# A change to a kernel

A Trainium2 kernel in raw Bass. Each change is traced through the code before it is run; then its result is given, and at the end why.

## The inputs

From the reference program:

~~~python
D_MODEL = 1024
BATCH = 1
SEQ = 256
DEPTH = 2
N_META = 16
D_FF = 2816
NORM_EPS = 1e-6
RET_HEADS = 4
RET_DK = 128
RET_DV = 128
RET_CHUNK = 128
GDN_HEADS = 4
GDN_DK = 128
GDN_DV = 128
GDN_CONV = 4
GDN_CHUNK = 64
GDN_QKV = 2 * GDN_HEADS * GDN_DK + GDN_HEADS * GDN_DV
SWA_HEADS = 8
SWA_KV_HEADS = 2
SWA_DH = 64
SWA_WINDOW = 128
SB_HEADS = 8
SB_DH = 64
ATT_BLOCK = 128
AB_WIDTHS = (RET_HEADS * RET_DK, RET_HEADS * RET_DK, RET_HEADS * RET_DV, RET_HEADS * RET_DV,
             GDN_QKV, GDN_HEADS * GDN_DV, GDN_HEADS, GDN_HEADS)
AB_IN = 2 * RET_HEADS * RET_DK + 2 * RET_HEADS * RET_DV + GDN_QKV + GDN_HEADS * GDN_DV + 2 * GDN_HEADS
AB_OUT = RET_HEADS * RET_DV + GDN_HEADS * GDN_DV
CD_WIDTHS = (SWA_HEADS * SWA_DH, SWA_KV_HEADS * SWA_DH, SWA_KV_HEADS * SWA_DH,
             SB_HEADS * SB_DH, SB_HEADS * SB_DH, SB_HEADS * SB_DH)
CD_IN = SWA_HEADS * SWA_DH + 2 * SWA_KV_HEADS * SWA_DH + 3 * SB_HEADS * SB_DH
_drawn_inputs = setup_inputs
def setup_inputs(seed: int = 0) -> dict:
    key = jax.random.key(seed)
    ks = jax.random.split(key, 16)
    f32 = jnp.float32
    n_even = (DEPTH + 1) // 2
    n_odd = DEPTH // 2
    def dense(k, shape, fan_in):
        return jax.random.normal(k, shape, f32) * fan_in ** -0.5
    x = jax.random.normal(ks[0], (BATCH, SEQ, D_MODEL), f32)
    meta_tokens = jax.random.normal(ks[1], (N_META, D_MODEL), f32)
    norm_gains = 1.0 + 0.01 * jax.random.normal(ks[2], (DEPTH, 6, D_MODEL), f32)
    ffn_w_gate = dense(ks[3], (DEPTH, 2, D_MODEL, D_FF), D_MODEL)
    ffn_w_up = dense(ks[4], (DEPTH, 2, D_MODEL, D_FF), D_MODEL)
    ffn_w_down = dense(ks[5], (DEPTH, 2, D_FF, D_MODEL), D_FF)
    ab_w_in = dense(ks[6], (n_even, D_MODEL, AB_IN), D_MODEL)
    ab_conv_w = dense(ks[7], (n_even, GDN_CONV, GDN_QKV), GDN_CONV)
    ab_a_log = jnp.log(jax.random.uniform(ks[8], (n_even, GDN_HEADS), f32, 1.0, 16.0))
    dt = jnp.exp(jax.random.uniform(ks[9], (n_even, GDN_HEADS), f32, math.log(1e-3), math.log(1e-1)))
    ab_dt_bias = dt + jnp.log(-jnp.expm1(-dt))
    ab_out_norm = 1.0 + 0.01 * jax.random.normal(ks[10], (n_even, GDN_DV), f32)
    ab_w_out = dense(ks[11], (n_even, AB_OUT, D_MODEL), AB_OUT)
    cd_w_in = dense(ks[12], (n_odd, D_MODEL, CD_IN), D_MODEL)
    cd_sinks = jax.random.normal(ks[13], (n_odd, SWA_HEADS), f32)
    cd_w_out = dense(ks[14], (n_odd, CD_OUT, D_MODEL), CD_OUT)
    return {"x": x, "meta_tokens": meta_tokens, "norm_gains": norm_gains,
            "ffn_w_gate": ffn_w_gate, "ffn_w_up": ffn_w_up, "ffn_w_down": ffn_w_down,
            "ab_w_in": ab_w_in, "ab_conv_w": ab_conv_w, "ab_a_log": ab_a_log, "ab_dt_bias": ab_dt_bias,
            "ab_out_norm": ab_out_norm, "ab_w_out": ab_w_out,
            "cd_w_in": cd_w_in, "cd_sinks": cd_sinks, "cd_w_out": cd_w_out}
def setup_inputs(seed=0):
    import zlib
    import numpy as np
    out = dict(_drawn_inputs(seed))
    spreads = {}
    factors = {'ab_out_norm': 8.0, 'cd_sinks': 8.0}
    for name, (base, spread) in spreads.items():
        noise = np.random.default_rng([zlib.crc32(name.encode()), seed]).standard_normal(out[name].shape)
        drawn = base * np.exp(spread * noise) if base else spread * noise
        out[name] = __import__('jax').numpy.asarray(drawn.astype(out[name].dtype))
    for name, factor in factors.items():
        out[name] = (out[name] * factor).astype(out[name].dtype)
    return out
~~~

## The kernel

This version passes the check below. Parts that the changes do not touch are left out, as marked.

~~~python
from contextlib import ExitStack
import concourse.bass as bass
from concourse import mybir
import numpy as np
F32 = mybir.dt.float32
F32R = mybir.dt.float32r
ALU = mybir.AluOpType
ACT = mybir.ActivationFunctionType
AX = mybir.AxisListType
P = 128
N_META = 16
SEQ = 256
T = N_META + SEQ
D = 1024
KD = D // P
FF = 2816
KF = FF // P
EPS = 1e-6
CB = 256
RAW = KD * CB
NR = 6
NW = 4
NPAIR = FF // CB
NBLK = D // CB
# ... lines 25 to 30 stand in the diff
EXP_SET = "natural_log_exp_and_others"
SILU_SET = "silu_and_others"
AB_IN = 4104
CD_IN = 2304
AB_CHUNKS = AB_IN // CB
CD_CHUNKS = CD_IN // CB
SUBLAYERS = [("ffn", 0), ("ab", 0), ("ffn", 0), ("ffn", 1), ("cd", 1), ("ffn", 1)]
SIZES = {"ffn": 2 * NPAIR + NDOWN, "ab": AB_CHUNKS + NBLK, "cd": CD_CHUNKS + NBLK}
# ... lines 39 to 49 left out
AB_ROT, AB_V = range(0, 4), range(4, 6)
HS, DH = 8, 64
# ... lines 52 to 55 left out
CD_ORDER = [3, 5, 4, 6, 2, 0, 1, 7, 8]
# ... lines 57 to 87 left out
class Steps:
    def __init__(self, engine, sem):
        self.engine, self.sem, self.n = engine, sem, 0
    def done(self, ins):
        ins.then_inc(self.sem, 1)
        self.n += 1
        self.engine.wait_ge(self.sem, self.n)
def build(nc, a, c, out):
    ctx = ExitStack()
    place = [nc.sbuf_base + (-nc.sbuf_base) % 64]
    def at(name, shape, dtype, where):
        return nc.alloc_sbuf_tensor_at(name, shape, dtype, offset=where)
# ... lines 100 to 106 left out
    def sem(name):
        return ctx.enter_context(nc.semaphore(name))
    with ctx:
        ring = place[0]
        raw = sb("raw", [NR, RAW])
        w_lo = at("w_lo", [P, NR, RAW], F32R, ring)
        w_hi = sb("w_hi", [NW, RAW], F32R)
        hT = sb("hT", [KD, T])
        yT = sb("yT", [KD, T])
# ... lines 116 to 120 left out
        ident = sb("ident", [P])
# ... lines 122 to 127 left out
        w_ba = sb("w_ba", [KD, 2 * HG])
# ... lines 129 to 134 left out
        y_sq = at("y_sq", [P, 2, 2, T], F32, scratch)
        h_sq = sb("h_sq", [KD // 2, 2, T])
        arena = place[0]
        hid_hi = at("hid_hi", [P, KF, T], F32R, arena)
# ... lines 139 to 147 stand in the diff
        gv = sb("gv", [HG, TP])
        gz = sb("gz", [HG, T])
        ba = sb("ba", [3, 2 * HG])
        beta9 = sb("beta9", [9])
# ... lines 152 to 195 left out
        before = sb("before", [SBW])
# ... lines 197 to 208 left out
        ps = ctx.enter_context(nc.psum_tensor("ps", [P, 8, BANK], F32))
# ... lines 210 to 216 left out
        s_raw = [sem(f"raw_loaded_{i}") for i in range(NR)]
        s_hi = sem("hi_split")
        s_lo = sem("lo_split")
        s_used = sem("chunk_used")
        s_silu = sem("silu_ready")
        s_hid = sem("hidden_ready")
        s_prod = sem("hidden_product_ready")
# ... lines 224 to 230 left out
        s_h = sem("h_group_ready")
        s_hsq = sem("h_squared")
        s_hadd = sem("h_squares_added")
        s_hsum = sem("h_squares_summed")
        s_pool = sem("pool_step")
        s_rstd = sem("rstd_ready")
        s_uhi = sem("u_hi_ready")
# ... lines 238 to 246 stand in the diff
        s_tab = sem("ab_tables_loaded")
        s_pads = sem("ab_pads_zeroed")
        s_wba = sem("ba_weights_scaled")
        s_ba = sem("ba_projected")
# ... lines 251 to 354 left out
        def over(col, shape):
            return col.unsqueeze(2).to_broadcast(shape)
        def mask(n, count):
            return masks[:, n:n + 1, :].to_broadcast([P, count, P])
        subs, n, f = [], 0, 0
        for kind, layer in SUBLAYERS:
            subs.append((kind, n, layer, f))
            n += SIZES[kind]
            f += kind == "ffn"
        n_chunks = n
# ... lines 365 to 370 stand in the diff
                    return KD
        def gain(layer, s, m):
            g = (layer * 6 + s) * KD + m
            return gains[:, g:g + 1]
        def norm_of(k):
            return 2 * (k % 3)
        def sum_bank(kind):
            return {"ffn": 3, "ab": 6, "cd": 7}[kind]
        def tokens(k):
            return slice(N_META if k == len(subs) - 1 else 0, T)
        def out_tokens(k):
            return slice(N_META if k >= len(subs) - 2 else 0, T)
        def rstd_two(slot, tok=slice(0, T)):
            return rstd[:, slot:slot + 1, tok].to_broadcast([P, 2, tok.stop - tok.start])
        def two(b, tok=slice(0, T)):
# ... lines 386 to 388 left out
        ffn_tokens = [tokens(k) for k, (kind, _, _, _) in enumerate(subs) if kind == "ffn"]
        def block_at(kind, i):
            return {"ffn": (0, 1, 2, 3), "ab": (2, 3, 0, 1), "cd": (0, 2, 1, 3)}[kind][i]
        XB = 2
        @block.sync
        def _(sp):
            sp.dma_start(ident[:, :], c["c_ident"]).then_inc(s_const, 16)
            sp.dma_start(x_tok[:, 0, :], a["x"][0, 0:P, :]).then_inc(s_in, 16)
            sp.dma_start(x_tok[:, 1, :], a["x"][0, P:2 * P, :]).then_inc(s_in, 16)
# ... lines 398 to 407 stand in the diff
                    wg = a["ffn_w_gate"][layer, f % 2].rearrange("(k p) c -> p k c", p=P)
                    wu = a["ffn_w_up"][layer, f % 2].rearrange("(k p) c -> p k c", p=P)
                    wd = a["ffn_w_down"][layer, f % 2].rearrange("(k p) c -> p k c", p=P)
                    for j in range(NPAIR - 1):
                        load(b + 2 * j, wg[:, :, j * CB:(j + 1) * CB])
                        load(b + 2 * j + 1, wu[:, :, j * CB:(j + 1) * CB])
                    if k == 0:
                        for dst, src in ((masks[:, :, :], c["c_masks"]), (swap[:, :], c["c_swap"]),
                                         (head_of[:, :], c["c_head_of"]),
                                         (w_ba[:, :, :], a["ab_w_in"][0, :, AB_CHUNKS * CB:AB_IN].rearrange(
                                             "(k p) c -> p k c", p=P)),
                                         (dt4[:, :], a["ab_dt_bias"].to_broadcast([P, HG])),
                                         (alog4[:, :], a["ab_a_log"].to_broadcast([P, HG])),
                                         (out_norm[:, :], a["ab_out_norm"].rearrange("o p -> p o"))):
# ... lines 422 to 427 stand in the diff
                if kind == "ab":
                    w_in = a["ab_w_in"][0].rearrange("(k p) c -> p k c", p=P)
                    w_out = a["ab_w_out"][0].rearrange("(k p) c -> p k c", p=P)
                    for n, (what, m) in enumerate(AB_ROLE):
                        c0 = AB_FIRST[what] + m * CB
                        load(b + n, w_in[:, :, c0:c0 + CB])
                        if n == 4:
                            sp.wait_ge(s_used, b + 1)
                            sp.wait_ge(s_hsum, k + 1)
                            sp.dma_start(rope[:, :, :], c["c_rope"]).then_inc(s_tab, 16)
                            sp.dma_start(decay[:, :, :], c["c_decay"]).then_inc(s_tab, 16)
                    for i in range(NBLK):
                        c0 = block_at("ab", i) * CB
                        load(b + AB_CHUNKS + i, w_out[:, :, c0:c0 + CB])
                if kind == "cd":
                    w_in = a["cd_w_in"][0].rearrange("(k p) c -> p k c", p=P)
                    w_out = a["cd_w_out"][0].rearrange("(k p) c -> p k c", p=P)
                    for n in range(CD_CHUNKS):
                        load(b + n, w_in[:, :, CD_ORDER[n] * CB:(CD_ORDER[n] + 1) * CB])
                        if n == 4:
                            sp.wait_ge(s_used, b + 1)
                            sp.wait_ge(s_hsum, k + 1)
                            sp.dma_start(window[:, :, :], c["c_window"]).then_inc(s_cdtab, 16)
                            sp.dma_start(before[:, :], c["c_before"]).then_inc(s_cdtab, 16)
                            sp.dma_start(sinks8[:, 1, :], a["cd_sinks"].to_broadcast([P, HS])).then_inc(s_cdtab, 16)
                            for h in range(4):
                                sp.dma_start(sinks2[h * TAIL:(h + 1) * TAIL, :],
                                             a["cd_sinks"][:, 2 * h:2 * h + 2].to_broadcast([TAIL, 2])).then_inc(s_cdtab, 16)
# ... lines 456 to 466 stand in the diff
            step = Steps(pool, s_pool)
            pool.memset(ones[:, :], 1.0).then_inc(s_ones, 1)
            for k, (kind, b, _, _) in enumerate(subs):
                if kind == "ab":
                    pool.wait_ge(s_used, b + 1)
# ... lines 472 to 479 left out
                    step.done(pool.tensor_tensor(dN[:, 8, :], dmat[:, 8, :], masks[:, LOWER32, :], ALU.mult))
# ... lines 481 to 489 left out
                if kind == "cd":
                    pool.wait_ge(s_used, b + 1)
# ... lines 492 to 494 left out
                    for x in range(2):
                        pool.wait_ge(s_ae, x + 1)
                        pool.tensor_tensor(zs[x][:, :, :], zs[x][:, :, :],
                                           before[:, :].unsqueeze(1).to_broadcast([P, 4, SBW]), ALU.mult).then_inc(s_am, 1)
        @block.scalar
        def _(act):
            step = Steps(act, s_act)
            def hi(n):
                if n >= n_chunks:
                    return
                act.wait_ge(s_raw[n % NR], 16 * (n // NR + 1))
                if n >= NW:
                    act.wait_ge(s_used, n - NW + 1)
                act.activation(w_hi[:, n % NW, 0:rows(n) * CB], raw[:, n % NR, 0:rows(n) * CB], ACT.Copy)\
                    .then_inc(s_hi, 1)
            def silu(f, j):
                act.wait_ge(s_gs, NPAIR * f + j + 1)
                g = gates[:, j % 2, :, ffn_tokens[f]]
                act.activation(g, g, ACT.Silu).then_inc(s_silu, 1)
            def hidden_hi(f, j):
                act.wait_ge(s_prod, 2 + NPAIR * f + j + 1)
# ... lines 516 to 518 left out
            def y_block(k, i, n):
                q, layer, blk = NBLK * k + i, subs[k][2], block_at(subs[k][0], i)
# ... lines 521 to 523 left out
                if last:
                    act.wait_ge(s_ytile, k + 1)
                    act.activation(y_sq[:, q % 2, 0, tok], ps[:, 2 * blk, tok], ACT.Square).then_inc(s_ysq0, 1)
                    act.activation(yT[:, 2 * blk, tok], ps[:, 2 * blk, tok], ACT.Copy,
                                   scale=gain(layer, norm_of(k) + 1, 2 * blk))
                act.wait_ge(s_used, n + 1)
                if last:
                    act.activation(y_sq[:, q % 2, 1, tok], ps[:, 2 * blk + 1, tok], ACT.Square).then_inc(s_ysq, 1)
                else:
                    act.activation(y_sq[:, q % 2, :, tok], two(2 * blk, tok), ACT.Square).then_inc(s_ysq, 1)
                for m in range(2 * blk + last, 2 * blk + 2):
                    act.activation(yT[:, m, tok], ps[:, m, tok], ACT.Copy, scale=gain(layer, norm_of(k) + 1, m))
            def inverse_root(slot, bank, log_scale, tok=slice(0, T)):
                step.done(act.activation(lnv[:, tok], ps[:, bank, tok], ACT.Ln, bias=EPS, scale=1.0 / D))
                act.activation(rstd[:, slot, tok], lnv[:, tok], ACT.Exp, bias=log_scale, scale=-0.5).then_inc(s_rstd, 1)
# ... lines 539 to 541 left out
            def pre_norm(k, kind, layer, b):
                def square(g):
                    act.activation(h_sq[:, g, :, :], hT[:, 2 * g:2 * g + 2, :], ACT.Square).then_inc(s_hsq, 1)
                for g in range(KD // 2):
                    for m in (2 * g, 2 * g + 1):
                        act.wait_ge(s_h, KD * k + m + 1)
# ... lines 548 to 558 left out
            def split_hi(half):
                act.wait_ge(s_m32, half + 1)
                if half == 0:
                    act.wait_ge(s_used, subs[1][1] + AB_CHUNKS)
                m = slice(4 * (half % 2), 4 * (half % 2) + 4)
                act.activation(u_hi[:, m, :], yT[:, m, :], ACT.Copy).then_inc(s_mhi, 1)
# ... lines 565 to 568 left out
            def ab(k, b):
                act.preload_act_table_set(SILU_SET)
                to = {"rg": rg, "gz": gz, "gq": gq, "gk": gk, "gv": gv}
                def l2_square(v, x, m, count):
                    act.wait_ge(s_csilu, (1, 2, 4)[v])
                    act.activation(l2sq[:, 0:count, :], x[:, m:m + count, 0:T], ACT.Square).then_inc(s_l2sq, 1)
                def l2_root(v, count):
# ... lines 576 to 580 left out
                    act.activation(l2r[:, 0:count, :], l2r[:, 0:count, :], ACT.Exp, scale=-0.5,
                                   bias=LN_QSCALE if v == 2 else 0.0).then_inc(s_l2r, 1)
                for st in range(AB_CHUNKS + 2):
# ... lines 584 to 596 left out
                    if 0 <= n < AB_CHUNKS:
# ... lines 598 to 602 left out
                        if n in AB_CONV[:-1]:
# ... lines 604 to 607 left out
                            for z in range(2):
                                t = 4 * ("gq", "gk", "gv").index(what) + 2 * m + z
                                ins = act.activation(cacc[:, q % 2, z, :], qraw[:, z, :], ACT.Copy,
                                                     scale=convw[:, 36 + t:37 + t])
# ... lines 612 to 632 left out
                    if st == 11:
# ... lines 634 to 639 left out
                        act.activation(small[:, 4, :].rearrange("p (t h) -> p t h", h=HG), ba[:, :, 0:HG], ACT.Exp,
                                       scale=-1.0).then_inc(s_xe, 1)
# ... lines 642 to 651 left out
                for lo_, hi_ in GROUPS:
                    act.activation(dmat[:, lo_:hi_, :], blocks(4 + lo_ // 4, lo_, hi_), ACT.Copy).then_inc(s_ATc, 1)
                split_hi(0)
                hi(b + AB_CHUNKS + 2)
                for r in range(3):
                    for g, (lo_, hi_) in enumerate(GROUPS):
                        act.wait_ge(s_round, 3 * r + g + 1)
                        for z in range(2 if r < 2 else 1):
                            src = blocks(4 * g + z, lo_, hi_) if g < 2 else ps[:, 2, z * P:(z + 1) * P]
                            ins = act.activation(PP[:, z, lo_:hi_, :], src, ACT.Copy)
                        ins.then_inc(s_P, 1)
                for m in range(3):
                    for g, (lo_, hi_) in enumerate(GROUPS[:2]):
                        act.wait_ge(s_w1, 2 * m + g + 1)
                        act.activation(w1[:, lo_:hi_, :], blocks(4 * g, lo_, hi_), ACT.Copy).then_inc(s_w1c, 1)
                for t, (lo_, hi_) in enumerate(GROUPS):
                    act.wait_ge(s_vn, t + 1)
                    act.activation(vnew[:, 0:hi_ - lo_, :], blocks(1, lo_, hi_), ACT.Copy).then_inc(s_vnc, 1)
                    act.wait_ge(s_o, t + 1)
                    act.activation(O[:, lo_:hi_, :], blocks(2, lo_, hi_), ACT.Copy).then_inc(s_oc2, 1)
                act.wait_ge(s_oc2, 3)
                act.activation(PP[:, 0, :, :], O, ACT.Square).then_inc(s_osq, 1)
                act.wait_ge(s_oss, 1)
                step.done(act.activation(r9[:, :], r9[:, :], ACT.Ln, bias=EPS, scale=1.0 / P))
                act.activation(r9[:, :], r9[:, :], ACT.Exp, scale=-0.5).then_inc(s_ort, 1)
                split_hi(1)
                out_projection(k, b + AB_CHUNKS)
            def cd(k, b):
                def stick_scores(x):
                    act.wait_ge(s_z, x + 1)
                    act.activation(zs[x][:, :, :], ps[:, 4:8, 0:SBW], ACT.Copy, scale=DH ** -0.5).then_inc(s_zc, 1)
# ... lines 683 to 685 left out
                def stick_exp(x):
                    act.wait_ge(s_aw, x + 1)
                    act.activation(zs[x][:, :, :], zs[x][:, :, :], ACT.Exp).then_inc(s_ae, 1)
                def stick_out(x):
                    act.wait_ge(s_so, x + 1)
                    act.activation(yT[:, 4 + 2 * x:6 + 2 * x, :], two(2), ACT.Copy).then_inc(s_soc, 1)
                def window_exps(u):
                    n, keys = unit_shape(u)
                    act.wait_ge(s_wm, u + 1)
                    for m in range(n):
                        act.activation(unit_probs(u)[:, m, :], unit_probs(u)[:, m, :], ACT.Exp,
                                       bias=wmx[:, u % 2, 0, m:m + 1], accum_out=wmx[:, u % 2, 2, m:m + 1])
                    act.activation(wmx[:, u % 2, 1, 0:n], wmx[:, u % 2, 3, 0:n], ACT.Exp).then_inc(s_we, 1)
                for st in range(1, CD_CHUNKS + 1):
# ... lines 700 to 703 left out
                    if st in (4, 6):
                        act.activation(lb[st // 6][:, :, :], lb[st // 6][:, :, :], ACT.Ln, bias=1.0).then_inc(s_sp, 1)
# ... lines 706 to 711 left out
                for t in range(3):
                    act.activation(sbv_tok[:, t, :], ps[:, 5 + t, :], ACT.Copy).then_inc(s_vTc, 1)
                for u in range(UNITS):
# ... lines 715 to 732 left out
                    src = ps[:, 6 + u % 2, :]
                    if u == 0:
                        act.activation(yT[:, 0:4, 0:P], blocks(6, 0, 4), ACT.Copy).then_inc(s_woc, 1)
                    elif u < 3:
                        act.activation(yT[:, 2 * u - 2:2 * u, P:2 * P], blocks(6 + u % 2, 0, 2), ACT.Copy).then_inc(s_woc, 1)
                    else:
                        act.activation(yT[:, 0:4, 2 * P:T], src[:, 0:64].rearrange("p (n c) -> p n c", c=16), ACT.Copy)\
                            .then_inc(s_woc, 1)
                act.wait_ge(s_woc, UNITS)
                act.activation(u_hi[:, 0:4, :], yT[:, 0:4, :], ACT.Copy).then_inc(s_mhi, 1)
                stick_out(1)
# ... lines 744 to 749 stand in the diff
                act.activation(hT[:, 4 * g:4 * g + 4, N_META + P:N_META + 2 * P],
                               ps[:, XB + 2 + g, :].rearrange("p (m t) -> p m t", m=4), ACT.Copy).then_inc(s_xc, 1)
                hi(g)
            act.wait_ge(s_gains, 1)
            for k, (kind, b, layer, f) in enumerate(subs):
                pre_norm(k, kind, layer, b)
                if kind == "ffn":
                    act.preload_act_table_set(SILU_SET)
                    silu(f, 0)
                    for s in range(1, NPAIR):
                        hi(b + 2 * s + 2)
                        hi(b + 2 * s + 3)
                        hidden_hi(f, s - 1)
                        silu(f, s)
# ... lines 764 to 769 stand in the diff
                            hi(n + t + 3)
                        y_block(k, blk, n + NT - 1)
                elif kind == "ab":
                    ab(k, b)
# ... lines 774 to 782 stand in the diff
            dve.sem_inc(s_hid, 2)
            dve.sem_inc(s_prod, 2)
            def lo(n):
                if n >= n_chunks:
                    return
                dve.wait_ge(s_hi, n + 1)
                src, dst = raw[:, n % NR, 0:rows(n) * CB], w_lo[:, n % NR, 0:rows(n) * CB]
                dve.tensor_tensor(dst, src, w_hi[:, n % NW, 0:rows(n) * CB].bitcast(F32), ALU.subtract)\
                    .then_inc(s_lo, 1)
            def scale_gate(b, f, j):
                dve.wait_ge(s_used, b + 2 * j + 1)
                dve.wait_ge(s_prod, NPAIR * f + j + 1)
# ... lines 795 to 797 left out
            def product(b, f, j):
                dve.wait_ge(s_used, b + 2 * j + 2)
                dve.wait_ge(s_silu, NPAIR * f + j + 1)
                dve.wait_ge(s_hid, NPAIR * f + j + 1)
# ... lines 802 to 804 left out
                dve.tensor_tensor(to, to, rstd_two(1, tok), ALU.mult).then_inc(s_prod, 1)
            def hidden_lo(f, j):
                dve.wait_ge(s_hhi, NPAIR * f + j + 1)
                to, tok = slice(2 * j, 2 * j + 2), ffn_tokens[f]
                dve.tensor_tensor(hid_lo[:, to, tok], prod[:, j % 2, :, tok], hid_hi[:, to, tok].bitcast(F32), ALU.subtract)\
                    .then_inc(s_hid, 1)
            def add_squares(k, blk):
# ... lines 812 to 814 left out
                if blk == 0:
                    if k:
                        dve.wait_ge(s_ysum, k)
                    dve.tensor_tensor(ss[:, tok], y_sq[:, q % 2, 0, tok], y_sq[:, q % 2, 1, tok], ALU.add).then_inc(s_ss, 1)
# ... lines 819 to 825 left out
            def update_h(k, m0, m1):
                m, tok = slice(m0, m1), out_tokens(k - 1)
                r = rstd[:, 0:1, tok].to_broadcast([P, m1 - m0, tok.stop - tok.start])
                step.done(dve.tensor_tensor(yT[:, m, tok], yT[:, m, tok], r, ALU.mult))
                dve.tensor_tensor(hT[:, m, tok], hT[:, m, tok], yT[:, m, tok], ALU.add).then_inc(s_h, m1 - m0)
            def input_lo(k, layer, g):
                for m in (2 * g, 2 * g + 1):
                    dve.wait_ge(s_uhi, KD * k + m + 1)
                    dve.scalar_tensor_tensor(u_lo[:, m, :], hT[:, m, :], gain(layer, norm_of(k), m),
                                             u_hi[:, m, :].bitcast(F32), ALU.mult, ALU.subtract).then_inc(s_ulo, 1)
            def make_input(k, kind, layer):
                if k:
                    dve.wait_ge(s_rstd, 2 * k)
                    update_h(k, 0, 1)
                    update_h(k, 1, 2)
# ... lines 841 to 850 stand in the diff
                dve.tensor_tensor(h_sq[:, 0, 0, :], h_sq[:, 0, 0, :], h_sq[:, 0, 1, :], ALU.add).then_inc(s_hadd, 1)
            def split_lo(half):
                dve.wait_ge(s_mhi, half + 1)
                m = slice(4 * (half % 2), 4 * (half % 2) + 4)
                dve.tensor_tensor(u_lo[:, m, :], yT[:, m, :], u_hi[:, m, :].bitcast(F32), ALU.subtract).then_inc(s_mlo, 1)
            def out_projection(k, b):
                for blk in range(NBLK):
                    lo(b + blk + 3)
                    add_squares(k, blk)
            def conv(n):
# ... lines 861 to 863 left out
                dve.wait_ge(s_used, subs[1][1] + n + 1)
# ... lines 865 to 871 left out
                for d in range(0 if own else 1, 4):
                    for m in range(2):
                        src = qraw[:, m, :]
# ... lines 875 to 882 left out
            def ab(k, b):
# ... lines 884 to 888 left out
                for st in range(AB_CHUNKS + 1):
# ... lines 890 to 940 left out
                    if n in AB_ROT:
# ... lines 942 to 948 left out
                        dve.tensor_tensor(to[:, m:m + 2, :], to[:, m:m + 2, :], rot[:, :, :], ALU.add).then_inc(s_rot, 1)
                        dve.wait_ge(s_rot, n + 1)
                    n = st - 1
                    if 0 <= n < AB_CHUNKS and n not in AB_CONV:
                        what, m = AB_ROLE[n]
                        dst = qraw[:, :, :] if n in AB_ROT else {"rv": rv, "rg": rg, "gz": gz}[what][:, 2 * m:2 * m + 2, :]
                        dve.wait_ge(s_used, b + n + 1)
                        dve.tensor_tensor(dst, two(2 * (n % 2)), rstd_two(1), ALU.mult).then_inc(s_evac, 1)
# ... lines 957 to 989 left out
                for g, (lo_, hi_) in enumerate(GROUPS):
                    src = blocks(4 + g, lo_, hi_) if g < 2 else ps[:, 7, 0:P].unsqueeze(1)
# ... lines 992 to 1001 left out
                for g, (lo_, hi_) in enumerate(GROUPS):
                    src = blocks(g, lo_, hi_) if g < 2 else ps[:, 7, P:2 * P].unsqueeze(1)
                    ins = dve.tensor_tensor(R[:, lo_:hi_, :], src, over(beta9[:, lo_:hi_], [P, hi_ - lo_, P]), ALU.mult)
                ins.then_inc(s_R, 1)
                for g, (lo_, hi_) in enumerate(GROUPS):
                    src = blocks(2 + g, lo_, hi_) if g < 2 else ps[:, 7, 0:P].unsqueeze(1)
# ... lines 1008 to 1013 left out
                for r in range(1, 4):
# ... lines 1015 to 1020 left out
                    for g, (lo_, hi_) in enumerate(GROUPS):
                        dve.wait_ge(s_round, 3 * r + g + 1)
                        src = [blocks(4 * g + 2 + z, lo_, hi_) if g < 2 else
# ... lines 1024 to 1042 left out
                for t, (lo_, hi_) in enumerate(GROUPS):
# ... lines 1044 to 1053 left out
                    if t == 1:
                        dve.wait_ge(s_o, 2)
                        step.done(dve.tensor_tensor(S[:, :, :], S[:, :, :], over(egl, [P, HG, P]), ALU.mult))
                        dve.tensor_tensor(S[:, :, :], S[:, :, :], blocks(3, 0, 4), ALU.add).then_inc(s_S, 1)
                dve.wait_ge(s_osq, 1)
                dve.tensor_reduce(r9[:, :], PP[:, 0, :, :], AX.X, ALU.add).then_inc(s_oss, 1)
# ... lines 1060 to 1063 left out
                for t, (c0, n) in enumerate(TOK):
                    src = blocks(t, 0, 4) if t < 2 else \
# ... lines 1066 to 1071 left out
            def cd(k, b):
# ... lines 1073 to 1076 left out
                def stick_log_rest(x):
                    dve.wait_ge(s_cdtab, 16 * 7)
                    step.done(dve.tensor_tensor(lm[x][:, :, :], lb[x][:, :, :], zs[x][:, :, :], ALU.subtract))
                    dve.tensor_tensor(lm[x][:, :, :], lm[x][:, :, :],
                                      before[:, :].unsqueeze(1).to_broadcast([P, 4, SBW]), ALU.mult).then_inc(s_lm, 1)
                def stick_exponents(x):
                    dve.wait_ge(s_cum, x + 1)
                    dve.tensor_tensor(zs[x][:, :, :], lb[x][:, :, :], ps[:, 4:8, 0:SBW], ALU.add).then_inc(s_aw, 1)
# ... lines 1085 to 1110 left out
                for st in range(1, CD_CHUNKS + 1):
# ... lines 1112 to 1115 left out
                    c_ = CD_ORDER[st - 1]
                    dve.wait_ge(s_used, b + st)
                    bank = 2 * ((st - 1) % 2)
                    if c_ == 2:
                        for head in range(2):
                            src = slice(head * DH, (head + 1) * DH)
# ... lines 1122 to 1138 left out
                step.done(dve.tensor_copy(sinks8[:, 0, :].rearrange("p (s a) -> p s a", s=2),
# ... lines 1140 to 1142 left out
                lo(b + CD_CHUNKS + 2)
                for u in range(UNITS):
                    if u + 1 < UNITS:
                        window_max(u + 1)
                    window_norm(u)
# ... lines 1148 to 1153 stand in the diff
            dve.tensor_copy(convw[:, :], ps[:, 1, 0:4 * 12]).then_inc(s_cwc, 1)
            dve.wait_ge(s_gains, 1)
            for g in range(2):
                dve.wait_ge(s_xT, 3 * g + 3)
                for t, (n, c0) in ((0, (P, N_META)), (2, (N_META, 0))):
                    src = ps[:, XB + 2 * t + g, 0:4 * n].rearrange("p (m t) -> p m t", m=4)
                    if t:
                        dve.wait_ge(s_xc, g + 1)
                    ins = dve.tensor_copy(hT[:, 4 * g:4 * g + 4, c0:c0 + n], src)
                ins.then_inc(s_h, 4)
                lo(g)
            for k, (kind, b, layer, f) in enumerate(subs):
                make_input(k, kind, layer)
                if k == 0:
                    lo(2)
                lo(b + 3)
                if kind == "ffn":
                    dve.wait_ge(s_rstd, 2 * k + 1)
                    scale_gate(b, f, 0)
                    for s in range(1, NPAIR):
                        product(b, f, s - 1)
                        lo(b + 2 * s + 2)
                        lo(b + 2 * s + 3)
                        scale_gate(b, f, s)
                        hidden_lo(f, s - 1)
# ... lines 1179 to 1184 stand in the diff
                        add_squares(k, blk)
                elif kind == "ab":
# ... lines 1187 to 1196 stand in the diff
                      tok=slice(0, T)):
                pe.wait_ge(s_lo, n + 1)
                for m in range(2):
                    for kk in range(rows(n)):
                        w = slice(kk * CB + m * P, kk * CB + m * P + P)
                        wh, wl = w_hi[:, n % NW, w], w_lo[:, n % NR, w]
                        o = ps[:, bank + m, tok]
                        pe.matmul(o, wh, rhs_hi[:, kk, tok], start=first and kk == 0, stop=False)
                        pe.matmul(o, wh, rhs_lo[:, kk, tok], start=False, stop=False)
                        ins = pe.matmul(o, wl, rhs_hi[:, kk, tok], start=False, stop=last and kk == rows(n) - 1)
# ... lines 1207 to 1210 left out
                ins.then_inc(s_used, 1)
            def first_tiles(k, n, bank, count):
                for z in range(count):
                    pe.wait_ge(s_lo, n + z + 1)
                tok = tokens(k)
                for g in range(KD // 2 + 1):
                    for lo_pass, g_ in ((False, g), (True, g - 1)):
                        if not 0 <= g_ < KD // 2:
                            continue
                        for kk in (2 * g_, 2 * g_ + 1):
                            pe.wait_ge(s_ulo if lo_pass else s_uhi, KD * k + kk + 1)
                            for z in range(count):
                                for m in range(2):
                                    w = slice(kk * CB + m * P, kk * CB + m * P + P)
                                    wh, wl = w_hi[:, (n + z) % NW, w], w_lo[:, (n + z) % NR, w]
                                    o = ps[:, bank + 2 * z + m, tok]
                                    if lo_pass:
                                        ins = pe.matmul(o, wh, u_lo[:, kk, tok], start=False, stop=kk == KD - 1,
                                                        skip_group_check=True)
# ... lines 1230 to 1232 left out
                ins.then_inc(s_used, count)
            def pair(b, f, j):
                pe.wait_ge(s_prod, NPAIR * f + j + 1)
# ... lines 1236 to 1241 left out
            def post_norm_sum(k):
# ... lines 1243 to 1246 left out
                pe.matmul(ps[:, 0, tok], ones[:, :], y_sq[:, 1, 1, tok], start=False, stop=True).then_inc(s_ysum, 1)
            def half_tile(n, bank, m, half, tok=slice(0, T)):
                for kk in range(4 * half, 4 * half + 4):
                    w = slice(kk * CB + m * P, kk * CB + m * P + P)
                    wh, wl = w_hi[:, n % NW, w], w_lo[:, n % NR, w]
                    for w_, u_ in ((wh, u_hi), (wh, u_lo), (wl, u_hi)):
# ... lines 1253 to 1258 stand in the diff
                def feat(x, q):
                    return x[:, q % 4, q // 4 * P:(q // 4 + 1) * P]
                def tails(bank, c0, x, rhs):
                    for h in range(HG):
# ... lines 1263 to 1404 left out
                for m in range(3):
# ... lines 1406 to 1413 left out
                    for g, (lo_, hi_) in enumerate(GROUPS[:2]):
                        pe.wait_ge(s_w1c, 2 * m + g + 1)
                        for q in range(lo_, hi_):
                            c_ = slice((q - lo_) * P, (q - lo_ + 1) * P)
# ... lines 1418 to 1470 left out
            def cd(k, b):
# ... lines 1472 to 1503 left out
                def window_scores(u):
                    if u:
                        pe.wait_ge(s_wst, u)
                    for h in range(HS):
                        s_, t_ = h % 2, h // 2
                        q, kk = cq[half(s_), t_, :], kdup[half(s_), h // 4, :]
# ... lines 1510 to 1540 left out
                for u in range(UNITS):
# ... lines 1542 to 1546 left out
                    for m in range(n):
                        src = unit_probs(u)[:, m, :]
# ... lines 1549 to 1580 left out
                for half_ in range(2):
                    pe.wait_ge(s_mlo, 3 + half_)
                    for i in range(2):
                        pe.wait_ge(s_lo, n + i + 1)
                        for m in range(2):
                            ins = half_tile(n + i, 2 * block_at("cd", i), m, half_, out_tokens(k))
                        if half_:
                            ins.then_inc(s_used, 1)
# ... lines 1589 to 1592 left out
            pe.transpose(ps[:, 0, 0:12 * KD], g_tok[:, :], ident[0:12 * KD, 0:12 * KD]).then_inc(s_gT, 1)
            pe.transpose(ps[:, 1, 0:4 * 12], cw_tok[:, :], ident[0:4 * 12, 0:4 * 12]).then_inc(s_cwT, 1)
            for g in range(2):
                for t, n in enumerate((P, P, N_META)):
                    for m in range(4):
                        src = x_tok[0:n, t, (4 * g + m) * P:(4 * g + m + 1) * P]
                        ins = pe.transpose(ps[:, XB + 2 * t + g, m * n:(m + 1) * n], src, ident[0:n, 0:n])
# ... lines 1600 to 1602 left out
            pe.wait_ge(s_h, KD)
            for k, (kind, b, layer, f) in enumerate(subs):
                if kind == "ffn":
                    pe.wait_ge(s_prod, NPAIR * f + 1)
                    first_tiles(k, b, pair_banks(0), 2)
                    pe.wait_ge(s_prod, NPAIR * f + 2)
                    tiles(b + 2, pair_banks(1), u_hi, u_lo, between=lambda: pre_norm_sum(k, kind), tok=tokens(k))
                    pe.wait_ge(s_rstd, 2 * k + 1)
# ... lines 1611 to 1616 stand in the diff
                            pe.wait_ge(s_hid, 2 + NPAIR * f + (k1 + 1) // 2)
                            tiles(b + 2 * NPAIR + NT * blk + t, 2 * blk, hid_hi[:, k0:k1, :], hid_lo[:, k0:k1, :],
                                  first=t == 0, last=t == NT - 1, final=blk == NBLK - 1 and t == NT - 1, tok=tokens(k))
                elif kind == "ab":
                    ab(k, b)
# ... lines 1622 to 1634 stand in the diff
    import concourse.bacc as bacc
    from concourse.bass_utils import run_bass_kernel_spmd
    nc = bacc.Bacc("TRN2", target_bir_lowering=False, num_devices=1)
    tables = shape_constants()
    arrays = {name: np.ascontiguousarray(inputs[name]) for name in INPUTS} | tables
    aps = {name: nc.dram_tensor(name, v.shape, mybir.dt.from_np(v.dtype), kind="ExternalInput").ap()
           for name, v in arrays.items()}
    out = nc.dram_tensor("out", (1, SEQ, D), F32, kind="ExternalOutput").ap()
    build(nc, aps, {name: aps[name] for name in tables}, out)
    return run_bass_kernel_spmd(nc, [arrays], core_ids=[0]).results[0]["out"]
~~~

## The check

Each version is built for the chip and then run in the instruction-level simulator with its race detector on. The run must end, and the outputs must be finite and agree with the reference within bounds. A version can fail by a data race, a semaphore race, a deadlock, NaN or inf, wrong values, a read of memory that it has not written, or a refusal by the build. The simulator fills memory that was never written with NaN and refuses most reads of bytes that still belong to an earlier tile. The race detector takes semaphore waits and drains, with what follows from them, as order. Queue order serves between TensorE's matmuls and transposes, except in the row-tile case below; on another engine it does not order a compute instruction's write after an earlier compute instruction's read, whatever the distance. It also counts as data races, when nothing orders them, two engines on one PSUM bank and 32-partition quadrant, reads included; two matmuls from different row tiles of one tiling mode into one bank and quadrant; and two Pool instructions in which different Q7 cores both read or both write the same 16 partitions, the cores being counted from each operand's start partition. A wait on an engine's compute instruction covers its earlier compute instructions. Most reads of SBUF or PSUM bytes last written under another tensor's name are refused, padding included.

## Change 1, to the kernel above

~~~diff
--- before.py
+++ after.py
@@ -25,6 +25,7 @@
 THIRDS = ((0, 8), (8, 15), (15, 22))
 NT = len(THIRDS)
 NDOWN = NBLK * NT
+LAST_ROWS = ((0, 4), (4, 8), (8, 12), (12, 16), (16, 19), (19, 22))
 BANK = 512
 LN_HALF = float(np.log(0.5))
 LN_QSCALE = float(-0.5 * np.log(128.0))
@@ -139,9 +140,14 @@
         hid_lo = at("hid_lo", [P, KF, T], F32R, arena + KF * T * 4)
         x_tok = at("x_tok", [P, 3, D], F32, arena)
         g_tok = at("g_tok", [12 * KD, P], F32, arena + 3 * D * 4)
-        o_tok = at("o_tok", [P, 2, D], F32, arena)
         cw_tok = at("cw_tok", [4 * 12, P], F32, arena + 3 * D * 4 + P * 4)
-        assert arena + 2 * KF * T * 4 <= nc.sbuf_usable_end
+        h_tok = at("h_tok", [P, 2, D], F32, arena + 2 * KF * T * 4)
+        g_row = at("g_row", [P, D], F32, arena + 2 * KF * T * 4 + 2 * D * 4)
+        y_sums = at("y_sums", [P, 2, 2], F32, arena + 2 * KF * T * 4 + 3 * D * 4)
+        y_root = at("y_root", [P, 2], F32, arena + 2 * KF * T * 4 + 3 * D * 4 + 64)
+        assert arena + 2 * KF * T * 4 + 3 * D * 4 + 128 <= nc.sbuf_usable_end
+        y_tok = yT[:, :, :].rearrange("p m t -> p (m t)")[:, 0:2 * D].rearrange("p (t c) -> p t c", c=D)
+        y_sq_tok = y_sq[:, :, :, :].rearrange("p a b t -> p (a b t)")[:, 0:2 * BANK]            .rearrange("p (t c) -> p t c", c=BANK)
         place[0] = scratch
         gq = sb("gq", [HG, TP])
         gk = sb("gk", [HG, TP])
@@ -238,9 +244,14 @@
         s_ulo = sem("u_lo_ready")
         s_act = sem("act_step")
         s_dve = sem("dve_step")
-        s_oT = sem("output_transposed")
-        s_oa = sem("first_output_tile_copied")
-        s_oc = sem("second_output_tile_copied")
+        s_grow = sem("last_gain_row_loaded")
+        s_hT = sem("last_input_transposed")
+        s_htok = sem("last_input_copied")
+        s_yt = sem("last_y_ready")
+        s_yts = sem("last_y_squared")
+        s_ytot = sem("last_y_squares_added")
+        s_yroot = sem("last_y_root_ready")
+        s_otok = sem("output_ready")
         s_out = sem("output_stored")
         s_cwT = sem("conv_weights_transposed")
         s_cwc = sem("conv_weights_copied")
@@ -365,6 +376,9 @@
         def rows(n):
             for kind, b, _, _ in subs:
                 if b <= n < b + SIZES[kind]:
+                    if b + SIZES[kind] == n_chunks and n - b >= 2 * NPAIR:
+                        k0, k1 = LAST_ROWS[(n - b - 2 * NPAIR) % len(LAST_ROWS)]
+                        return 2 * (k1 - k0)
                     if kind == "ffn" and n - b >= 2 * NPAIR:
                         k0, k1 = THIRDS[(n - b - 2 * NPAIR) % NT]
                         return k1 - k0
@@ -398,10 +412,10 @@
             sp.dma_start(x_tok[0:N_META, 2, :], a["meta_tokens"]).then_inc(s_in, 16)
             sp.dma_start(cw_tok[:, :], a["ab_conv_w"][0].rearrange("k (m p) -> (k m) p", p=P)).then_inc(s_in, 16)
             sp.dma_start(g_tok[:, :], a["norm_gains"].rearrange("l s (m p) -> (l s m) p", p=P)).then_inc(s_in, 16)
-            def load(n, src):
+            def load(n, src, cols=CB):
                 if n >= NR:
                     sp.wait_ge(s_used, n - NR + 1)
-                dst = raw[:, n % NR, 0:rows(n) * CB].rearrange("p (k c) -> p k c", c=CB)
+                dst = raw[:, n % NR, 0:rows(n) * CB].rearrange("p (k c) -> p k c", c=cols)
                 sp.dma_start(dst, src).then_inc(s_raw[n % NR], 16)
             for k, (kind, b, layer, f) in enumerate(subs):
                 if kind == "ffn":
@@ -422,6 +436,13 @@
                             sp.dma_start(dst, src).then_inc(s_const, 16)
                     load(b + 2 * NPAIR - 2, wg[:, :, FF - CB:FF])
                     load(b + 2 * NPAIR - 1, wu[:, :, FF - CB:FF])
+                    if k == len(subs) - 1:
+                        sp.dma_start(g_row[:, :], a["norm_gains"][layer, norm_of(k) + 1:norm_of(k) + 2, :].to_broadcast([P, D]))\
+                            .then_inc(s_grow, 16)
+                        for z in range(2):
+                            for i, (k0, k1) in enumerate(LAST_ROWS):
+                                load(b + 2 * NPAIR + len(LAST_ROWS) * z + i, wd[:, k0:k1, z * BANK:(z + 1) * BANK], BANK)
+                        continue
                     for blk in range(NBLK):
                         for t, (k0, k1) in enumerate(THIRDS):
                             load(b + 2 * NPAIR + NT * blk + t, wd[:, k0:k1, blk * CB:(blk + 1) * CB])
@@ -456,11 +477,11 @@
                     for i in range(NBLK):
                         c0 = block_at("cd", i) * CB
                         load(b + CD_CHUNKS + i, w_out[:, :, c0:c0 + CB])
-            for g in range(2):
-                cols = slice(g * BANK, (g + 1) * BANK)
-                for t, copied in enumerate((s_oa, s_oc)):
-                    sp.wait_ge(copied, g + 1)
-                    sp.dma_start(out[0, t * P:(t + 1) * P, cols], o_tok[:, t, cols]).then_inc(s_out, 16)
+            for t in range(2):
+                for z in range(2):
+                    cols = slice(z * BANK, (z + 1) * BANK)
+                    sp.wait_ge(s_otok, 2 * t + z + 1)
+                    sp.dma_start(out[0, t * P:(t + 1) * P, cols], y_tok[:, t, cols]).then_inc(s_out, 16)
             sp.wait_ge(s_out, 64)
         @block.gpsimd
         def _(pool):
@@ -744,6 +765,30 @@
                 act.wait_ge(s_soc, 2)
                 act.activation(u_hi[:, 4:8, :], yT[:, 4:8, :], ACT.Copy).then_inc(s_mhi, 1)
                 out_projection(k, b + CD_CHUNKS)
+            def last_down(f, b):
+                n = b + 2 * NPAIR
+                for i in range(2):
+                    hi(n + i + 3)
+                for t in range(2):
+                    for z in range(2):
+                        act.wait_ge(s_hT, 2 * t + z + 1)
+                        act.activation(h_tok[:, t, z * BANK:(z + 1) * BANK], ps[:, 4 + 2 * t + z, :], ACT.Copy)\
+                            .then_inc(s_htok, 1)
+                for z in range(2):
+                    for i in range(len(LAST_ROWS)):
+                        if z or i > 1:
+                            hi(n + len(LAST_ROWS) * z + i + 3)
+                    for t in range(2):
+                        act.wait_ge(s_used, n + len(LAST_ROWS) * (z + 1)) if t else act.wait_ge(s_yt, z + 1)
+                        if z:
+                            act.wait_ge(s_yts, t + 1)
+                        act.activation(y_sq_tok[:, t, :], ps[:, 2 * z + t, :], ACT.Square, accum_out=y_sums[:, t, z:z + 1])\
+                            .then_inc(s_yts, 1)
+                        if z:
+                            act.wait_ge(s_ytot, t + 1)
+                            step.done(act.activation(y_root[:, t:t + 1], y_root[:, t:t + 1], ACT.Ln, bias=EPS, scale=1.0 / D))
+                            act.activation(y_root[:, t:t + 1], y_root[:, t:t + 1], ACT.Exp, bias=LN_HALF, scale=-0.5)\
+                                .then_inc(s_yroot, 1)
             act.preload_act_table_set(EXP_SET)
             for g in range(2):
                 act.wait_ge(s_xT, 3 * g + 2)
@@ -764,6 +809,9 @@
                     hidden_hi(f, NPAIR - 1)
                     hi(b + 2 * NPAIR + 2)
                     act.preload_act_table_set(EXP_SET)
+                    if k == len(subs) - 1:
+                        last_down(f, b)
+                        break
                     for blk in range(NBLK):
                         n = b + 2 * NPAIR + NT * blk
                         for t in range(NT):
@@ -774,9 +822,6 @@
                 else:
                     cd(k, b)
                 post_norm(k, kind)
-            for g in range(2):
-                act.wait_ge(s_oT, 2 * g + 1)
-                act.activation(o_tok[:, 0, g * BANK:(g + 1) * BANK], ps[:, 2 + g, :], ACT.Copy).then_inc(s_oa, 1)
         @block.vector
         def _(dve):
             step = Steps(dve, s_dve)
@@ -841,10 +886,7 @@
                 for g in range(KD // 2):
                     if k and g + 1 < KD // 2:
                         update_h(k, 2 * g + 2, 2 * g + 4)
-                    if k < len(subs):
-                        input_lo(k, layer, g)
-                if k == len(subs):
-                    return
+                    input_lo(k, layer, g)
                 for g in range(1, KD // 2):
                     dve.wait_ge(s_hsq, KD // 2 * k + g + 1)
                     step.done(dve.tensor_tensor(h_sq[:, 0, :, :], h_sq[:, 0, :, :], h_sq[:, g, :, :], ALU.add))
@@ -1148,6 +1190,26 @@
                 split_lo(2)
                 split_lo(3)
                 out_projection(k, b + CD_CHUNKS)
+            def last_down(f, b):
+                n = b + 2 * NPAIR
+                for z in range(2):
+                    cols = slice(z * BANK, (z + 1) * BANK)
+                    for i in range(len(LAST_ROWS)):
+                        lo(n + len(LAST_ROWS) * z + i + 3)
+                    if z == 0:
+                        dve.wait_ge(s_grow, 16)
+                        dve.wait_ge(s_htok, 4)
+                    for t in range(2):
+                        dve.wait_ge(s_yts, 2 * z + t + 1)
+                        if z:
+                            dve.tensor_tensor(y_root[:, t:t + 1], y_sums[:, t, 0:1], y_sums[:, t, 1:2], ALU.add).then_inc(s_ytot, 1)
+                        step.done(dve.tensor_tensor(y_tok[:, t, cols], ps[:, 2 * z + t, :], g_row[:, cols], ALU.mult))
+                        if z:
+                            dve.wait_ge(s_yroot, t + 1)
+                            for x in range(2):
+                                c_ = slice(x * BANK, (x + 1) * BANK)
+                                dve.scalar_tensor_tensor(y_tok[:, t, c_], y_tok[:, t, c_], y_root[:, t:t + 1], h_tok[:, t, c_],
+                                                         ALU.mult, ALU.add).then_inc(s_otok, 1)
             dve.wait_ge(s_gT, 1)
             dve.tensor_copy(gains[:, :], ps[:, 0, 0:12 * KD]).then_inc(s_gains, 1)
             dve.wait_ge(s_cwT, 1)
@@ -1179,6 +1241,9 @@
                     product(b, f, NPAIR - 1)
                     hidden_lo(f, NPAIR - 1)
                     lo(b + 2 * NPAIR + 2)
+                    if k == len(subs) - 1:
+                        last_down(f, b)
+                        break
                     for blk in range(NBLK):
                         for t in range(NT):
                             lo(b + 2 * NPAIR + NT * blk + t + 3)
@@ -1187,10 +1252,6 @@
                     ab(k, b)
                 else:
                     cd(k, b)
-            make_input(len(subs), "none", 0)
-            for g in range(2):
-                dve.wait_ge(s_oT, 2 * g + 2)
-                dve.tensor_copy(o_tok[:, 1, g * BANK:(g + 1) * BANK], ps[:, 4 + g, :]).then_inc(s_oc, 1)
         @block.tensor
         def _(pe):
             def tiles(n, bank, rhs_hi, rhs_lo, first=True, last=True, final=False, between=None,
@@ -1253,6 +1314,32 @@
                         ins = pe.matmul(ps[:, bank + m, tok], w_, u_[:, kk, tok], start=kk == 0 and w_ is wh and u_ is u_hi,
                                         stop=kk == KD - 1 and w_ is wl, skip_group_check=True)
                 return ins
+            def last_down(f, b):
+                for z in range(2):
+                    for i, (k0, k1) in enumerate(LAST_ROWS):
+                        n = b + 2 * NPAIR + len(LAST_ROWS) * z + i
+                        pe.wait_ge(s_lo, n + 1)
+                        pe.wait_ge(s_hid, 2 + NPAIR * f + (k1 + 1) // 2)
+                        for t in range(2):
+                            o, tok = ps[:, 2 * z + t, :], slice(N_META + t * P, N_META + (t + 1) * P)
+                            for kk in range(k0, k1):
+                                w = slice((kk - k0) * BANK, (kk - k0 + 1) * BANK)
+                                wh, wl = w_hi[:, n % NW, w], w_lo[:, n % NR, w]
+                                pe.matmul(o, hid_hi[:, kk, tok], wh, start=kk == 0, stop=False, skip_group_check=True)
+                                pe.matmul(o, hid_hi[:, kk, tok], wl, start=False, stop=False, skip_group_check=True)
+                                ins = pe.matmul(o, hid_lo[:, kk, tok], wh, start=False, stop=kk == KF - 1,
+                                                skip_group_check=True)
+                            if t == 0 and k1 == KF:
+                                ins.then_inc(s_yt, 1)
+                        ins.then_inc(s_used, 1)
+                        if z == 0 and i == 0:
+                            pe.wait_ge(s_prod, 2 + NPAIR * f + NPAIR)
+                            for t in range(2):
+                                for g in range(2):
+                                    for m in range(4):
+                                        src = hT[:, 4 * g + m, N_META + t * P:N_META + (t + 1) * P]
+                                        ins = pe.transpose(ps[:, 4 + 2 * t + g, m * P:(m + 1) * P], src, ident[:, :])
+                                    ins.then_inc(s_hT, 1)
             def mm(o, lhsT, rhs, start=True, stop=True):
                 return pe.matmul(o, lhsT, rhs, start=start, stop=stop, skip_group_check=True)
             def ab(k, b):
@@ -1611,6 +1698,10 @@
                     tiles(b + 3, pair_banks(1) + 2, u_hi, u_lo, tok=tokens(k))
                     for j in range(2, NPAIR):
                         pair(b, f, j)
+                    if k == len(subs) - 1:
+                        pe.wait_ge(s_prod, 2 + NPAIR * f + NPAIR - 1)
+                        last_down(f, b)
+                        break
                     for blk in range(NBLK):
                         pe.wait_ge(s_prod, 2 + NPAIR * f + NPAIR - 1 + (blk > 0))
                         for t, (k0, k1) in enumerate(THIRDS):
@@ -1622,13 +1713,6 @@
                 else:
                     cd(k, b)
                 post_norm_sum(k)
-            for g in range(2):
-                for t in range(2):
-                    pe.wait_ge(s_h, KD * len(subs) + 4 * g + 4)
-                    for m in range(4):
-                        src = hT[:, 4 * g + m, N_META + t * P:N_META + (t + 1) * P]
-                        ins = pe.transpose(ps[:, 2 + 2 * t + g, m * P:(m + 1) * P], src, ident[:, :])
-                    ins.then_inc(s_oT, 1)
 INPUTS = ["x", "meta_tokens", "norm_gains", "ffn_w_gate", "ffn_w_up", "ffn_w_down", "ab_w_in", "ab_conv_w",
           "ab_a_log", "ab_dt_bias", "ab_out_norm", "ab_w_out", "cd_w_in", "cd_sinks", "cd_w_out"]
 def kernel(**inputs):
~~~

### Trace

1. The diff, hunk by hunk.
   - `LAST_ROWS` is added: six row ranges over KF=22.
   - `o_tok` goes. `h_tok`, `g_row`, `y_sums` and `y_root` stand after `hid_lo`, `y_tok` is a view of `yT`, and `y_sq_tok` is a view of `y_sq`. The assert grows.
   - Three semaphores go and eight are added.
   - `rows(n)` has a case for the last 12 chunks.
   - `load` takes `cols`. The sync queue loads `g_row` and 512-wide down chunks.
   - The output DMAs read `y_tok` on `s_otok`.
   - Scalar, vector and tensor queues each get `last_down` with a `break`, and the tail after the loop goes.
   - `make_input` loses its `len(subs)` case.

2. Chunk numbering. SIZES for "ffn" is 22+NDOWN=34, so the last sublayer has 12 down chunks, and `LAST_ROWS` twice is 12. Let n=b+22. `rows` gives 2*(k1-k0) = 8,8,8,8,6,6, so 2048 or 1536 elements, which is k1-k0 rows of 512. The raw slot holds 2048. `load` reshapes with c=512 to k1-k0 rows, matching `wd[:, k0:k1, z*BANK:(z+1)*BANK]`. The matmul slices end at (k1-k0)*512, inside the part written.

3. Matmul operands. `pe.matmul(o, hid_hi[:, kk, tok], wh, ...)` has 128 stationary columns (the tokens) and 512 moving columns, all F32R; the output is 512 fp32, one bank, the limit the Trainium skill states on its PSUM page. `start` holds only for `hid_hi` by `wh` at kk=0, and `stop` at kk=21. Each group has its own bank 2z+t, so no start clears another group's bits. The product is y[token, channel], with the same three hi/lo terms as `tiles`.

4. Which banks are busy? `pair_banks` is not printed. In `first_tiles` and `tiles` a pair spans four banks, and `sum_bank("ffn")`=3 is filled before chunk b+3, the latter waiting on `s_rstd`. With pair 0 still unread, bank 3 must belong to pair 1, so odd pairs use 0 to 3 and even pairs 4 to 7. Pair 9 is in 0 to 3 and pair 10 in 4 to 7. `s_prod` starts at 2 and product j brings it to 2+11f+j+1. The wait for 2+11f+10 covers products 0 to 9, so banks 0 to 3 are free. The transposes into banks 4 to 7 wait for 2+11f+11, product 10. Closed.

5. Do two engines meet in a bank afterwards? z=0: ACT squares bank 0 after `s_yt` 1 while PE fills bank 1. ACT takes bank 1 after `s_used` n+6. DVE reads bank t only after `s_yts` t+1, the completion of ACT's read. z=1 repeats this in banks 2 and 3 with `s_yts` 3 and 4. Banks 4 to 7 are read by ACT per `s_hT`, in order t, g, matching 4+2t+z. Each bank is finished before its increment.

6. Hidden-row waits. k1=4 waits for s_hid 2+11f+2, giving rows 0 to 3. k1=19 gives 10 pairs, rows 0 to 19. k1=22 gives 11. f=3 uses tokens 16 to 271, and the two `tok` slices are 16:144 and 144:272. Nothing unwritten is read.

7. Can the queues block? By the end of the pair loop, ACT has done hi up to n+1, then n+2; DVE likewise in lo. ACT then does hi(n+3), needing s_used n, and hi(n+4), needing n+1: PE increments for chunk n before its transposes, and chunk n needs only lo(n) beyond the waits for product 9 and for s_hid 2+11f+2. ACT next waits for the four `s_hT`; PE waits for product 10, which DVE issues before its own `last_down` and which needs no later ACT work. Closed.

8. Middle and last trips. ACT does hi(n+5) to hi(n+8), the last needing s_used n+5, so chunk n+4 done. DVE does lo up to n+8, then waits for `s_htok` 4, already given. PE finishes chunk n+5 and both squares run. In z=1, hi(n+9), hi(n+10), hi(n+11) need s_used n+6, n+7, n+8: PE has lo up to n+8 at hand, so none waits on DVE's later work. DVE does lo(n+9) to lo(n+11) after its z=0 products; later indices return. Loads need s_used six chunks back. No cycle.

9. The root exchange. DVE waits for `s_yts` 3, adds `y_sums` columns into `y_root[:,0]` and raises `s_ytot`. ACT waits for 1, does Ln with `step.done`, then Exp and `s_yroot`. DVE meanwhile forms `y_tok` and waits for `s_yroot` 1. ACT then squares t=1 and DVE waits for `s_yts` 4. Both square sums were completed before the add, since `s_yts` 2+t+1 covers the earlier ones. Square's second trip into `y_sq_tok[:, t]` waits for `s_yts` t+1.

10. Does `y_tok` overwrite `yT` before its last read? The last reads are in `update_h(5, ...)` on DVE, whose order on the queue is not enough. The first product is awaited with `step.done`, and the following add raises `s_h`; ACT's `pre_norm` waits on `s_h`, and DVE later waits on ACT's `s_yts`. So the reads precede the write. `y_tok` spans 2048 of 2176 elements. All 1024 channels of each t are written by z=0 and z=1, each awaited, before `scalar_tensor_tensor` reads them. The DMA reads a half only after its own `s_otok`.

11. New bytes overlaid by mixer tensors? `place[0] = scratch` lets those reach past `arena`. The `g_row` DMA follows load(b+21), which waits for s_used b+16; that chunk needed later DVE and ACT work than cd, and Pool's cd products feed those. ACT's `h_tok` write is later still. `g_row` is read after `s_grow` 16, `h_tok` after `s_htok` 4, both under their own names. The space total cannot be formed from the printed lines.

12. Values. `norm_of(5)+1` is 5, the row the old gain used, along channels now. `hT` transposed is after `update_h(5)`, with tokens from 16. The result is h + y·gain·exp(-0.5·ln(mean+EPS)+LN_HALF). The unseen post-norm line sets the old factor; the printed `LN_HALF` is consistent with a half for "ffn". `accum_out` is used as in `window_exps`.

13. Output count: four DMAs of 16 give 64, as awaited. The removed tail's waits served only the removed accesses.

14. No fault is found. The riskiest access is `y_tok` over `yT`, closed by the `s_h` to `s_yts` chain; next are banks 4 to 7, closed by the `s_prod` wait. The unseen space total leaves some doubt. The forecast is a pass.

Verdict before the run: it passes the check (chance of passing: 85 in 100).

### Result

The version passed the check. It also gave the right result on a Trainium2 chip.

## Why change 1 passed

A near version failed with a semaphore race:

~~~text
SemaphoreRace: PE (I-12096) increments semaphore 115:chunk_used from 162 to 163 and is not ordered after SP (I-493)'s wait for it >= 160, which can be met by PE (I-12029) (incremented it to 160) and also by this update: on hardware the wait may pass after either.
~~~

From that version to this one:

~~~diff
--- before.py
+++ after.py
@@ -148,5 +148,5 @@
         assert arena + 2 * KF * T * 4 + 3 * D * 4 + 128 <= nc.sbuf_usable_end
         y_tok = yT[:, :, :].rearrange("p m t -> p (m t)")[:, 0:2 * D].rearrange("p (t c) -> p t c", c=D)
-        y_sq_tok = y_sq[:, :, :, :].rearrange("p a b t -> p (a b t)")[:, 0:BANK]
+        y_sq_tok = y_sq[:, :, :, :].rearrange("p a b t -> p (a b t)")[:, 0:2 * BANK]            .rearrange("p (t c) -> p t c", c=BANK)
         place[0] = scratch
         gq = sb("gq", [HG, TP])
@@ -780,6 +780,8 @@
                             hi(n + len(LAST_ROWS) * z + i + 3)
                     for t in range(2):
-                        act.wait_ge(s_yt, 2 * z + t + 1)
-                        act.activation(y_sq_tok, ps[:, 2 * z + t, :], ACT.Square, accum_out=y_sums[:, t, z:z + 1])\
+                        act.wait_ge(s_used, n + len(LAST_ROWS) * (z + 1)) if t else act.wait_ge(s_yt, z + 1)
+                        if z:
+                            act.wait_ge(s_yts, t + 1)
+                        act.activation(y_sq_tok[:, t, :], ps[:, 2 * z + t, :], ACT.Square, accum_out=y_sums[:, t, z:z + 1])\
                             .then_inc(s_yts, 1)
                         if z:
@@ -1328,11 +1330,7 @@
                                 ins = pe.matmul(o, hid_lo[:, kk, tok], wh, start=False, stop=kk == KF - 1,
                                                 skip_group_check=True)
-                            if k1 == KF:
+                            if t == 0 and k1 == KF:
                                 ins.then_inc(s_yt, 1)
-                                ins = None
-                        if ins is None:
-                            pe.sem_inc(s_used, 1)
-                        else:
-                            ins.then_inc(s_used, 1)
+                        ins.then_inc(s_used, 1)
                         if z == 0 and i == 0:
                             pe.wait_ge(s_prod, 2 + NPAIR * f + NPAIR)
~~~

The weak point is the end of each column half. There the last matmul of t=0 must signal `s_yt`, and chunk completion must still reach `s_used`. This version keeps `ins.then_inc(s_used, 1)` on the last t=1 matmul and lets ACT wait on `s_used` for t=1, so every `s_used` increment in `last_down` fires on a matmul's completion.

The near version gave that matmul's increment to `s_yt`, set `ins = None` and issued `pe.sem_inc(s_used, 1)`. Here n=157, so the step from 162 to 163 is chunk 162: z=0, k1=22, exactly that `sem_inc`. I-12029 finished chunk 159. SP's wait for 160 guards the load of chunk 165 into ring slot 3, whose bytes hold chunk 159's `w_lo`.

The deciding rule is the Trainium skill's PSUM page: a sequencer-only semaphore operation waits for earlier instructions to be dispatched, not completed; engine-attached updates fire on completion, and MATMULs complete in order. The message fits it: the wait may pass after either update. An early increment could let the load overwrite weights still in use (not run).

The trace in hindsight. The forecast was right. Step 5 decides the bank handover through `s_used` n+6, and step 8 recounts correctly: loads wait six chunks back. Neither asked whether each `s_used` increment rides on a matmul, which is the property the near version lost; so the real risk was closed only in part. Step 4's bank assignment rests on the unprinted `pair_banks`, step 11 on a space total it could not form, and step 12 on the unseen post-norm factor. The pass settles the space and factor doubts for this check, and the simulator found no bank conflict.

To carry over. When a TensorE loop gains a second signal at its end, check that every increment of a semaphore guarding buffer reuse is attached to the matmul that finishes the use, not issued as a separate `sem_inc` that nothing orders after that matmul and after the increments that earlier waits count.
